# A change to a kernel

A Trainium2 kernel in raw Bass. Each change is traced through the code before it is run; then its result is given, and at the end why.

## The inputs

From the reference program:

~~~python
D_MODEL = 1024
BATCH = 1
SEQ = 256
DEPTH = 2
CONV_CH = D_MODEL // 2
CONV_WIDTH = 31
SB_HEADS = 8
SB_HEAD_DIM = 64
SB_WIDTH = SB_HEADS * SB_HEAD_DIM
Q_BLOCK = 128
EV_IN = 2 * CONV_CH + 3 * SB_WIDTH
EV_OUT_IN = CONV_CH + SB_WIDTH
LRU_WIDTH = D_MODEL
LRU_BLOCKS = 8
LRU_BLOCK_SIZE = LRU_WIDTH // LRU_BLOCKS
LRU_CONV_WIDTH = 4
LRU_C = 8.0
N_GROUPS = 4
EXPERTS_PER_GROUP = 4
N_EXPERTS = N_GROUPS * EXPERTS_PER_GROUP
TOP_K = 2
GROUP_SCORE_K = 2
D_FF_EXPERT = 512
MOE_BLOCK = 128
N_EVEN = (DEPTH + 1) // 2
N_ODD = DEPTH // 2
EPS = 1e-6
GRID_W = 64
CTX_LEN = 256
HEAD_DIM = 64
BLOCK = 128
WINDOW = 128
A_HEADS = 4
A_KV_HEADS = 2
B_HEADS = 4
B_KV_HEADS = 2
C_HEADS = 8
C_Q_RANK = 256
C_KV_RANK = 128
C_NOPE_DIM = 64
C_ROPE_DIM = 32
C_V_DIM = 64
D_MIX = (A_HEADS + B_HEADS) * HEAD_DIM + C_HEADS * C_V_DIM
D_FF = 4 * D_MODEL
ROPE_THETA = 10000.0
NORM_EPS = 1e-6
NEG_INF = -1e30
DEEPNORM_ALPHA = (2 * DEPTH) ** 0.25
DEEPNORM_BETA = (8 * DEPTH) ** -0.25
def setup_inputs(seed=0):
    out = dict(first_inputs(seed))
    for name, value in second_inputs(seed + 1).items():
        if name != "x":
            out[name + "_2"] = value
    return out
def setup_inputs(seed=0):
    import zlib
    import numpy as np
    out = dict(_drawn_inputs(seed))
    spreads = {}
    factors = {'ev_dw_b': 3.266,
     'ev_ln_g': 3.429,
     'ev_ln_b': 5.492,
     'ev_q_g': 2.865,
     'ev_k_g': 4.342,
     'od_conv_b': 2.675,
     'od_rg_b': 8.0,
     'od_ig_b': 4.665,
     'ctx_2': 6.501,
     'c_ctx_2': 2.748,
     'b_mod_2': 7.107,
     'sink_a_2': 64.0,
     'q_norm_b_2': 8.0,
     'k_norm_b_2': 8.0,
     'mla_q_norm_2': 8.0,
     'mla_kv_norm_2': 8.0,
     'w_uq_2': 5.377,
     'w_uk_2': 5.838}
    for name, (base, spread) in spreads.items():
        noise = np.random.default_rng([zlib.crc32(name.encode()), seed]).standard_normal(out[name].shape)
        drawn = base * np.exp(spread * noise) if base else spread * noise
        out[name] = __import__('jax').numpy.asarray(drawn.astype(out[name].dtype))
    for name, factor in factors.items():
        out[name] = (out[name] * factor).astype(out[name].dtype)
    return out
~~~

## The kernel

This version passes the check below. Parts that the changes do not touch are left out, as marked.

~~~python
import math
from collections import deque
from contextlib import ExitStack
import numpy as np
import concourse.bass as bass
from concourse import mybir
P = 128
CW = 2048
NSLOT = 8
NCHUNK = 24 * 4 + 1 + 14 + 13 + 2 * 96 + 2 * 44
CAP = 128
EPS = 1e-6
# ... lines 13 to 108 left out
        assert self.real or key not in self.at
# ... lines 110 to 113 left out
    def dve(self, *key):
        return self._name("dve", key)
    def act(self, *key):
        return self._name("act", key)
# ... lines 118 to 123 left out
    def wait_ge(self, eng, *key):
        if self.real:
            self._ge(eng, *self.at[key])
# ... lines 127 to 134 left out
    def __init__(self, banks, before=None):
# ... lines 136 to 145 left out
MUL, ADD, MAX, MIN, SUB = ALU.mult, ALU.add, ALU.max, ALU.min, ALU.subtract
WORK = 24640
MW = 2560
HEADS = (0, 2, 1, 3, 4, 6, 5, 7) + tuple(range(8, 16))
EXPERT = (("w1", 0), ("w3", 0), ("w1", 1), ("w3", 1), ("w2", 0), ("w2", 1))
def k8(ap, n):
    return ap.rearrange("p (k n) -> p k n", n=n)
def bc(ap, n):
    return ap.unsqueeze(1).broadcast_to([ap.shape[0], n, ap.shape[1]])
def build(nc, d):
    plan, freed = [], []
    with ExitStack() as ctx:
        big = [("HH", 8 * 512), ("XX", 8 * 512), ("work", WORK)] + [(f"ring{i}", CW) for i in range(NSLOT)]
        def sb(name, n):
            return ctx.enter_context(nc.sbuf_tensor(name, [P, n], F32))
        with ExitStack() as first:
            HHt, XXt, work, *ring = [first.enter_context(nc.sbuf_tensor(n, [P, w], F32)) for n, w in big]
        halves = {n: ctx.enter_context(nc.sbuf_tensor(n + "_halves", [P, w], R)) for n, w in big}
# ... lines 164 to 180 left out
        ring = [t[:, :] for t in ring] + [work[:, WORK - 5 * CW:WORK - 4 * CW]]
        XX = k8(XXt[:, :], 512)
        HH = k8(HHt[:, :], 512)
        X1, H1, O1 = XX[:, :, 0:256], HH[:, :, 0:256], HH[:, :, 256:512]
        sqw = k8(work[:, 0:2048], 256)
        rst, std = work[:, 2048:2304], work[:, 2304:2560]
# ... lines 187 to 193 left out
        def r_(ap):
            return halves[ap.tensor.name][:, ap.offset:ap.offset + ap.shape[1]]
        def f_(ap):
            return r_(ap).bitcast(F32)
        def area(start):
            at = [start]
            def wk(n):
                at[0] += n
                return work[:, at[0] - n:at[0]]
# ... lines 203 to 214 left out
        def ring_of(key):
            return ring[slot_of[key]]
# ... lines 217 to 231 left out
        class Modulation:
# ... lines 233 to 241 left out
            def pe_chunk(self, pe, g, k):
# ... lines 243 to 249 left out
                for t in range(4):
                    m = pe.matmul(bank[7][32 * t:32 * t + n, :], c, ring_of(key)[:, 512 * t:512 * t + 512], start=False, stop=k == 7,
                                  skip_group_check=True)
                m.then_inc(st.pe("used", key), 1)
            def act_rows(self, act, g, rows):
                self.st.wait_ge(act, "used", (self.which, self.l, 7, g))
                act.activation(rows[0:98], k8(bank[7][0:98, :], 256), ACT.Copy).then_inc(self.st.act("rows", g), 1)
# ... lines 257 to 291 left out
            def act(self, act, i):
                M, g, k = self.at(i)
                if k == 8:
                    M.act_rows(act, g, self.rows)
            def dve(self, dve, i):
                M, g, k = self.at(i)
                if k == 9:
                    M.dve_flush(dve, g)
                    if i + 1 < 10 * len(self.thirds):
                        M.wait_mod(dve, g)
                        M, g, _ = self.at(i + 1)
                        M.dve_zero(dve, g)
        class Dotted:
            def __init__(self, M, which, l, at, first):
                self.M, self.which, self.l, self.first = M, which, l, first
                self.cond, self.prod = [work[:, at + 1024 * i:at + 1024 * i + 1024] for i in range(2)], work[:, at + 2048:at + 3072]
# ... lines 308 to 316 left out
            def act(self, act, i):
                if i == self.first - 1:
                    st = self.M.st
                    loaded(act, ("conds",))
                    for q in range(2):
                        t = act.activation(self.cond[q], ring_of(("conds",))[:, 1024 * q:1024 * q + 1024], ACT.Silu)
                    t.then_inc(st.act("used", ("conds",)), 1)
            def dve(self, dve, i):
                i -= self.first
                if 0 <= i < 24:
                    M, st, key = self.M, self.M.st, (self.which, self.l, i)
                    loaded(dve, key)
                    st.wait_ge(dve, "used", ("conds",))
                    w = k8(ring_of(key), 1024)
                    before = ("column", 2 * i - 1, M.n((i - 1) // 8) - 1) if i else None
                    for a in range(2):
                        for q in range(M.n(i // 8)):
                            j = 2 * i + a
                            if before:
                                st.wait_ge(dve, *before)
                            t = dve.tensor_tensor_reduce(self.prod, w[:, a, :], self.cond[q], 1.0, par_(M.bias, j), MUL, ADD, M.mod[:, j, q:q + 1])
                            before = ("column", j, q)
                            t.then_inc(st.dve(*before), 1)
                    st.at["used", key] = st.at["mod", i // 8] = st.at[before]
# ... lines 341 to 344 left out
        class Norm:
# ... lines 346 to 363 left out
            def act(self, act, wait_x=None):
                st = self.st
                if self.summed is None:
                    for k in range(8):
                        wait_x(act, k)
                        act.activation(sqw[:, k, :], X1[:, k, :], ACT.Square).then_inc(st.act("square", k), 1)
                if self.next:
                    self.next.split_act(act, 0)
                    self.next.split_act(act, 1)
                self.summed.wait_ge(act, "sum") if self.summed else st.wait_ge(act, "sum")
                act.activation(std, self.sum, ACT.Sqrt, scale=1.0 / 1024, bias=EPS).then_inc(st.act("root"), 1)
                if self.bg:
                    for i in (*self.early, *self.late):
                        self.bg.act(act, i)
                st.wait_ge(act, "m1")
                for g in sorted(set(self.need)):
                    self.M.wait_mod(act, g)
                for k in range(0, 8, 2):
                    st.wait_ge(act, "n", k)
                    act.activation(H1[:, k, :], sqw[:, k, :], ACT.Identity, scale=m1t[:, k:k + 1],
                                   bias=self.M.mod[:, self.s0 + k, 0:1]).then_inc(st.act("h", k), 1)
# ... lines 385 to 389 left out
            def dve(self, dve):
                st, s0, mod = self.st, self.s0, self.M.mod
                if 0 in self.early:
                    self.bg.begin(dve)
                if not self.own:
                    self.dve_gain(dve)
                if self.next:
                    self.next.split_dve(dve, 0)
                    self.next.split_dve(dve, 1)
                st.wait_ge(dve, "root")
                dve.reciprocal(rst, std).then_inc(st.dve("rs"), 1)
                st.wait_ge(dve, "rs")
                for k in range(8):
                    dve.tensor_tensor(sqw[:, k, :], X1[:, k, :], rst, MUL).then_inc(st.dve("n", k), 1)
                if 0 in self.early:
                    for i in (*self.early, *self.late):
                        self.bg.dve(dve, i)
                if self.own:
                    self.dve_gain(dve)
                st.wait_ge(dve, "m1")
                for k in range(1, 8, 2):
                    st.wait_ge(dve, "n", k)
                    dve.tensor_scalar(H1[:, k, :], sqw[:, k, :], m1t[:, k:k + 1], mod[:, s0 + k, 0:1], MUL, ADD).then_inc(st.dve("h", k), 1)
# ... lines 413 to 415 left out
        class Even:
            def __init__(self, bg):
                self.st, self.bg = stage("even"), bg
                wk, _ = area(MW)
# ... lines 420 to 444 left out
            def pe(self, pe, norm):
                st = self.st
                norm.wait_h(pe)
                for j in range(10):
                    key = ("evin", j)
                    w = k8(ring_of(key), 256)
# ... lines 451 to 518 left out
            def act(self, act):
# ... lines 520 to 532 left out
                for j in (8, 9):
                    self.bg.act(act, j)
                    st.wait_ge(act, "used", ("evin", j))
                    act.activation(self.vt[:, :, 256 * (j - 8):256 * (j - 8) + 256], self.pv(j), ACT.Copy).then_inc(st.act("evicted", ("p", j)), 1)
                for i in range(12):
# ... lines 538 to 553 left out
                    if i >= 4 and i % 2:
# ... lines 555 to 557 left out
                        act.activation(O1[:, 4 + c, :], bank[self.o.of["o", c][0]][:, 0:256], ACT.Copy).then_inc(st.act("evicted", ("o", c)), 1)
                        st.wait_ge(act, "evicted", ("o", c))
                        self.next.high_x(act, 4 + c)
                for j in range(2):
                    self.next.split_act(act, j)
# ... lines 563 to 573 left out
                for j in range(2, 4):
                    self.next.split_act(act, j)
# ... lines 576 to 612 left out
            def dve(self, dve):
# ... lines 614 to 670 left out
                for j in range(2):
                    self.next.split_dve(dve, j)
# ... lines 673 to 675 left out
                dve.tensor_tensor(cv, cv, bc(mu, 4), SUB).then_inc(st.dve("centred"), 1)
# ... lines 677 to 682 left out
                for s in range(34, 38):
                    self.bg.dve(dve, s)
                for c in range(4):
                    self.next.low_x(dve, c)
                for j in range(2, 4):
                    self.next.split_dve(dve, j)
        class Out:
            def __init__(self, name, key, M, bg, first):
                self.st, self.key, self.M, self.bg, self.first = stage(name), key, M, bg, first
                self.ro = Rota(list(range(6)))
                self.high = [work[:, WORK - CW * (i + 1):WORK - CW * i] for i in (3, 2, 1, 0)]
                self.X = [k8(halves["HH"][:, :], 512)[:, :, 256 * i:256 * i + 256] for i in range(2)]
                for j in range(4):
                    chunk(self.st, key, j)
                    self.ro.take("p", j)
                    bg.plan(first + j)
            def split_act(self, act, j):
                key = (self.key, j)
                loaded(act, key)
                act.activation(r_(self.high[j]), ring_of(key), ACT.Copy).then_inc(self.st.act("high", j), 1)
            def split_dve(self, dve, j):
                w = ring_of((self.key, j))
                self.st.wait_ge(dve, "high", j)
                dve.tensor_tensor(r_(w), w, r_(self.high[j]).bitcast(F32), SUB).then_inc(self.st.dve("low", j), 1)
            def high_x(self, act, k):
                act.activation(self.X[0][:, k, :], O1[:, k, :], ACT.Copy).then_inc(self.st.act("xh", k), 1)
            def low_x(self, dve, k):
                self.st.wait_ge(dve, "xh", k)
                dve.tensor_tensor(self.X[1][:, k, :], O1[:, k, :], self.X[0][:, k, :].bitcast(F32), SUB).then_inc(self.st.dve("xl", k), 1)
            def pe(self, pe):
                st = self.st
                def squares(m):
                    st.wait_ge(pe, "square", m)
                    return pe.matmul(bank[6][:, 0:256], ones, sqw[:, m, :], start=m == 0, stop=m == 7)
                xh, xl = self.X
                for j in range(4):
                    key = (self.key, j)
                    wh, wl = k8(r_(self.high[j]), 256), k8(r_(ring_of(key)), 256)
                    b = bank_of(pe, st, self.ro, "p", j)
                    st.wait_ge(pe, "low", j)
                    for m in range(2):
                        for n, k in enumerate(self.rows):
                            st.wait_ge(pe, "xl", k)
                            c = slice(P * m, P * m + P)
                            t = mm3(pe, b[:, 256 * m:256 * m + 256], (wh[:, k, c], wl[:, k, c]), (xh[:, k, :], xl[:, k, :]), n == 0, n == 7)
                    t.then_inc(st.pe("used", key), 1)
                    self.bg.pe(pe, self.first + j)
                    if j > 0:
# ... lines 731 to 734 left out
            def dve(self, dve):
                st, mod = self.st, self.M.mod
                for j in range(4):
                    self.M.wait_mod(dve, 1)
                    st.wait_ge(dve, "used", (self.key, j))
                    b = bank[self.ro.of["p", j][0]]
                    for m in range(2):
                        o = 2 * j + m
                        dve.scalar_tensor_tensor(out=X1[:, o, :], in0=b[:, 256 * m:256 * m + 256], scalar=mod[:, 16 + o, 0:1], in1=X1[:, o, :],
                                                 op0=MUL, op1=ADD).then_inc(st.dve("x", o), 1)
                        if m == 1:
                            st.at["evicted", ("p", j)] = st.at["x", o]
                        st.wait_ge(dve, "x", o)
                        dve.tensor_tensor(sqw[:, o, :], X1[:, o, :], X1[:, o, :], MUL).then_inc(st.dve("square", o), 1)
                    self.bg.dve(dve, self.first + j)
            def act(self, act):
                for j in range(4):
                    self.bg.act(act, self.first + j)
            def wait_ge(self, eng, key):
                self.st.wait_ge(eng, key)
        class Moe:
            def __init__(self, l, bg, M, first, n):
                self.l, self.st, self.more, self.bg, self.M, self.next = l, stage(f"moe{l}"), stage(f"more{l}"), bg, M, None
                self.steps = range(first - 4, first), range(first, first + n), range(first + n, 10 * len(bg.thirds))
                wk, at = area(MW)
                self.rows = [k8(f_(work[:, 0:2048]), 1024), k8(halves["HH"][:, :].bitcast(F32), 512)]
                self.rowsr = [k8(r_(work[:, 0:2048]), 1024), k8(halves["HH"][:, :], 512)]
                self.sl = work[:, 2048:2560]
# ... lines 763 to 772 left out
                assert at[0] <= WORK - 5 * CW
                self.buf = [work[:, WORK - CW * (i + 1):WORK - CW * i] for i in range(4)]
                self.high = [k8(r_(b), 256) for b in self.buf]
                at = self.xg[2][0].offset
                self.more_w = [k8(work[:, at:at + CW], 256), HH[:, :, 256:512]]
# ... lines 778 to 846 left out
            def high_of(self, i):
                return self.high[self.nth[i] % len(self.high)]
            def split_act(self, act, *which):
                st, n = self.st, len(self.high)
                for i in which:
                    key, nth = self.w[i], self.nth[i]
                    loaded(act, key)
                    if nth >= n:
                        st.wait_ge(act, "used", self.w[self.cut[nth - n]])
                    act.activation(self.high_of(i), k8(ring_of(key), 256), ACT.Copy).then_inc(st.act("high", i), 1)
            def split_dve(self, dve, *which):
                st = self.st
                for i in which:
                    w = ring_of(self.w[i])
                    st.wait_ge(dve, "high", i)
                    dve.tensor_tensor(k8(r_(w), 256), k8(w, 256), self.high_of(i).bitcast(F32), SUB).then_inc(st.dve("low", i), 1)
            def weight(self, i):
                return self.high_of(i), k8(r_(ring_of(self.w[i])), 256)
# ... lines 865 to 905 left out
            def pe_alone(self, pe, t, g, b, left, first, last):
                st, (i,) = self.st, self.group[t][g]
                right = self.weight(i)
                st.wait_ge(pe, "low", i)
# ... lines 910 to 914 left out
            def pe_both(self, pe, t, g, b, left, first, last):
# ... lines 916 to 918 left out
                for k in range(4):
                    for h, i in enumerate(self.group[t][g]):
                        c = slice(CAP // 2 * h, CAP // 2 * h + CAP // 2)
                        m = pe.matmul(b[c, :], left[:, k, c], ring_of(self.w[i])[:, 512 * k:512 * k + 512], start=first and k == 0, stop=last and k == 3,
# ... lines 923 to 1055 left out
            def act_spread(self, act, st, ro, e, pt, g):
# ... lines 1057 to 1062 left out
                act.activation(r_(pt), b[:, 0:256], ACT.Copy).then_inc(st.act("PT", e), 1)
                n = CAP // len(ROUNDS[e]) if st is self.st else CAP
                for h in range(CAP // n):
                    c = slice(n * h, n * h + n)
                    t = act.activation(g[c, 0:1], b[c, 256 + h:257 + h], ACT.Copy)
# ... lines 1068 to 1073 left out
            def act_y(self, act, st, ro, e, j, used, g):
# ... lines 1075 to 1079 left out
                act.activation(r_(self.yg[0][:, c]), bank[ro.of["down", e, j][0]][:, :], ACT.Copy, scale=g[:, 0:1]).then_inc(st.act("yh", e, j), 1)
# ... lines 1081 to 1083 left out
            def act_fill(self, act, p, half, i):
# ... lines 1085 to 1087 left out
                act.activation(to, b, ACT.Copy).then_inc(st.act("evicted", ("fill", p, half, i)), 1)
            def act(self, act):
                st, ro = self.st, self.ro
                self.split_act(act, 0, 1)
                st.wait_ge(act, "logits")
                act.activation(self.sc, bank[4][:, 0:32], ACT.Sigmoid).then_inc(st.act("scores"), 1)
                for i in range(4):
                    a, h = divmod(i, 2)
                    st.wait_ge(act, "rows", i)
                    act.activation(self.rowsr[0][:, a, 512 * h:512 * h + 512], bank[ro.of["rows", i][0]][:, :], ACT.Copy).then_inc(st.act("rows high", i), 1)
# ... lines 1098 to 1107 left out
                self.split_act(act, 2, 3)
                for e in range(NR + 1):
                    n = self.ahead(e)
                    if e > 0:
                        self.split_act(act, *self.due(e, 0))
# ... lines 1113 to 1116 left out
                        if self.shared(e - 1):
                            act.activation(self.aT[0], b, ACT.Copy).then_inc(st.act("evicted", ("turn", e - 1)), 1)
                        else:
                            act.activation(r_(self.aT[0]), b, ACT.Copy).then_inc(st.act("ah", e - 1), 1)
                    if e == NR and self.next:
                        st.wait_ge(act, *self.used(NR - 1, 5))
                        self.next.split_act(act, 0)
                        self.next.split_act(act, 1)
                    if e < NR:
                        self.act_silu(act, st, ro, e, self.used(e, 1)[1])
                    if 0 < e < NR:
                        self.split_act(act, *self.due(e, 1))
# ... lines 1129 to 1132 left out
                    if e == 0:
                        self.split_act(act, *range(4, AHEAD))
                    else:
                        self.split_act(act, *self.due(e, 2))
                    if n:
                        self.act_fill(act, *n, 1)
                    self.split_act(act, *self.due(e, 0 if e == 0 else 3))
# ... lines 1140 to 1143 left out
                    self.split_act(act, *self.due(e, 1 if e == 0 else 4))
# ... lines 1145 to 1148 left out
                    if e == 0:
                        self.split_act(act, *self.due(0, 2))
                        self.split_act(act, *self.due(0, 3))
                    else:
                        self.split_act(act, *self.due(e, 5))
# ... lines 1154 to 1175 left out
            def pick(self, dve, p):
# ... lines 1177 to 1180 left out
                st.wait_ge(dve, "place halves")
# ... lines 1182 to 1193 left out
            def dve_y(self, dve, st, ro, e, j, g):
                c = slice(512 * j, 512 * j + 512)
                st.wait_ge(dve, "yh", e, j)
                dve.scalar_tensor_tensor(out=r_(self.yg[1][:, c]), in0=bank[ro.of["down", e, j][0]][:, :], scalar=g[:, 0:1],
                                         in1=r_(self.yg[0][:, c]).bitcast(F32), op0=MUL, op1=SUB).then_inc(st.dve("evicted", ("down", e, j)), 1)
# ... lines 1199 to 1255 left out
            def add_halves(self, dve, t, j):
# ... lines 1257 to 1260 left out
                high, low = [k8(f_(a), 256)[:, :, c] for a in self.xg[(2 * (t // 2) + j) % 3]]
                dve.tensor_tensor(self.whole(t, j), high, low, ADD).then_inc(st.dve("whole", t, j), 1)
            def order(self, dve):
# ... lines 1264 to 1266 left out
                dve.scalar_tensor_tensor(out=key, in0=bank[5][:, 32:48], scalar=16.0, in1=con_("down"), op0=MUL, op1=ADD).then_inc(st.dve("keys"), 1)
                st.wait_ge(dve, "keys")
# ... lines 1269 to 1279 left out
                dve.tensor_tensor(out, out, bc(con_("shift"), 2), SUB).then_inc(st.dve("place halves"), 1)
# ... lines 1281 to 1299 left out
            def dve(self, dve, end):
# ... lines 1301 to 1303 left out
                self.split_dve(dve, 0, 1)
# ... lines 1305 to 1308 left out
                for i in range(4):
                    a, h = divmod(i, 2)
                    b = 4 * a + 2 * h
                    st.wait_ge(dve, "rows high", i)
                    dve.tensor_tensor(self.rowsr[1][:, b:b + 2, 0:256], k8(bank[ro.of["rows", i][0]][:, :], 256),
                                      k8(self.rows[0][:, a, 512 * h:512 * h + 512], 256), SUB).then_inc(st.dve("evicted", ("rows", i)), 1)
# ... lines 1315 to 1326 left out
                self.split_dve(dve, 2, 3)
                for e in range(NR + 1):
                    if e > 1:
                        self.dve_y(dve, st, ro, e - 2, 1, self.g[e % 2])
                        self.split_dve(dve, *self.due(e - 1, 5))
                    if e < NR and self.shared(e):
                        self.add_halves(dve, e, 1)
                    if e > 0 and not self.shared(e - 1):
                        st.wait_ge(dve, "ah", e - 1)
                        dve.tensor_tensor(r_(self.aT[1]), bank[ro.of["turn", e - 1][0]][:, :], r_(self.aT[0]).bitcast(F32),
                                          SUB).then_inc(st.dve("evicted", ("turn", e - 1)), 1)
                    if e < NR - 2 and e % 2 == 0:
                        self.pick(dve, e // 2 + 1)
                    if e == 0:
                        self.dve_times(dve, st, ro, 0, self.used(0, 3)[1])
                        self.split_dve(dve, *range(4, AHEAD))
                    for g in range(3):
                        self.split_dve(dve, *self.due(e, g))
                    if e == NR and self.next:
                        for k in range(8):
                            self.next.low_x(dve, self.next.st.dve, k, 1)
                        self.next.split_dve(dve, 0)
                        self.next.split_dve(dve, 1)
                    if 0 < e < NR:
                        self.dve_times(dve, st, ro, e, self.used(e, 3)[1])
                    self.split_dve(dve, *self.due(e, 3))
                    if e > 0:
                        self.dve_y(dve, st, ro, e - 1, 0, self.g[(e - 1) % 2])
                        self.split_dve(dve, *self.due(e, 4))
# ... lines 1356 to 1396 left out
                        self.dve_y(dve, st, ro, e, j, self.g[0])
        regs = {}
        class Odd:
            def __init__(self, bg, first):
                self.st, self.bg, self.steps = stage("odd"), bg, range(first, first + 8)
                wk, _ = area(MW)
                self.xp = k8(wk(8 * 259), 259)
# ... lines 1404 to 1411 stand in the diff
                    chunk(self.st, "odin", j)
                    self.ro.take("p", j)
                    bg.plan(self.steps[j - 4])
                chunk(self.st, "rgig")
                for n in range(8):
                    self.ro.take("g", n)
                for j in range(4):
# ... lines 1419 to 1423 left out
            def split_act(self, act, n):
                st, key = self.st, self.keys[n]
                loaded(act, key)
                if n in (4, 5, 6):
                    st.wait_ge(act, "used", self.keys[n - 4])
                act.activation(self.high[n], k8(ring_of(key), 256), ACT.Copy).then_inc(st.act("high", n), 1)
            def split_dve(self, dve, n):
                st, w = self.st, ring_of(self.keys[n])
                st.wait_ge(dve, "high", n)
                dve.tensor_tensor(k8(r_(w), 256), k8(w, 256), self.high[n].bitcast(F32), SUB).then_inc(st.dve("low", n), 1)
            def pe_half(self, pe, j):
                st, key = self.st, ("odin", j)
                n = self.keys.index(key)
                (xh, xl), wh, wl = self.X, self.high[n], k8(r_(ring_of(key)), 256)
                b = bank_of(pe, st, self.ro, "p", j)
                st.wait_ge(pe, "low", n)
                for m in range(2):
                    for k in range(8):
                        st.wait_ge(pe, "xl", k)
                        c = slice(P * m, P * m + P)
                        t = mm3(pe, b[:, 256 * m:256 * m + 256], (wh[:, k, c], wl[:, k, c]), (xh[:, k, :], xl[:, k, :]), k == 0, k == 7)
                t.then_inc(st.pe("used", key), 1)
            def pe(self, pe, norm):
# ... lines 1447 to 1450 left out
                w = k8(ring_of(("rgig",)), 128)
# ... lines 1452 to 1461 left out
            def act(self, act):
# ... lines 1463 to 1468 left out
                for k in range(8):
                    norm2.st.wait_ge(act, "h", k)
                    act.activation(self.X[0][:, k, :], H1[:, k, :], ACT.Copy).then_inc(st.act("xh", k), 1)
                self.split_act(act, 2)
                for j in range(4, 8):
                    c = 2 * (j % 4)
                    if j == 4:
                        self.split_act(act, 3)
                    st.wait_ge(act, "used", ("odin", j))
# ... lines 1478 to 1484 stand in the diff
                    b = bank[self.ro.of["g", n][0]]
# ... lines 1486 to 1491 stand in the diff
                    st.wait_ge(act, "r", n)
                    act.activation(self.th[:, n, :], self.rr[:, n, :], ACT.Tanh, scale=ls8[:, n:n + 1]).then_inc(st.act("tanh", n), 1)
                    act.activation(self.rr[:, n, :], self.rr[:, n, :], ACT.Exp, scale=ls8[:, n:n + 1]).then_inc(st.act("a", n), 1)
                st.wait_ge(act, "one less square")
                act.activation(self.th, self.th, ACT.Sqrt, scale=-1.0).then_inc(st.act("mult"), 1)
                for j in range(4):
                    st.wait_ge(act, "used", ("odin", j))
                    act.activation(self.yb[:, 2 * j:2 * j + 2, :], self.pv(j), ACT.Gelu_apprx_tanh).then_inc(st.act("evicted", ("p", j)), 1)
                    if j:
# ... lines 1501 to 1503 left out
                        out1.split_act(act, j - 1)
# ... lines 1505 to 1507 left out
                out1.split_act(act, 3)
            def dve(self, dve):
# ... lines 1510 to 1514 left out
                for k in range(8):
                    st.wait_ge(dve, "xh", k)
                    dve.tensor_tensor(self.X[1][:, k, :], H1[:, k, :], self.X[0][:, k, :].bitcast(F32), SUB).then_inc(st.dve("xl", k), 1)
                self.split_dve(dve, 2)
# ... lines 1519 to 1545 left out
                self.split_dve(dve, 3)
                for n in range(8):
                    if n % 2 and n > 1:
                        self.split_dve(dve, 4 + n // 2 - 1)
                    st.wait_ge(dve, "evicted", ("p", 4 + n // 2))
                    dve.tensor_scalar(xc[:, n, :], xp[:, n, 0:256], par_("odw", 4 * n), par_("odb", n), MUL, ADD).then_inc(st.dve("tap", n, 0), 1)
                    for q in range(1, 4):
# ... lines 1553 to 1563 stand in the diff
                    st.wait_ge(dve, "a", n)
                dve.tensor_tensor(sqw, self.rr, self.rr, MUL).then_inc(st.dve("aa"), 1)
                st.wait_ge(dve, "aa")
                def flat(ap):
                    return ap.rearrange("p c n -> p (c n)")
                dve.scalar_tensor_tensor(out=flat(self.th), in0=flat(sqw), scalar=1.0, in1=flat(self.th), op0=ADD, op1=MUL).then_inc(st.dve("one less square"), 1)
                st.wait_ge(dve, "mult")
# ... lines 1571 to 1577 stand in the diff
                    st.wait_ge(dve, "evicted", ("p", n // 2))
                    dve.tensor_tensor(O1[:, n, :], xc[:, n, :], self.yb[:, n, :], MUL).then_inc(st.dve("o", n), 1)
                    if n > 1 and n % 2:
                        out1.low_x(dve, n - 3)
                        out1.low_x(dve, n - 2)
                    if n in (5, 7):
                        out1.split_dve(dve, n // 2 - 2)
                for n in (6, 7):
                    out1.low_x(dve, n)
                out1.split_dve(dve, 2)
                out1.split_dve(dve, 3)
        class Mix:
            def __init__(self, l, M, bg):
# ... lines 1591 to 1604 left out
                self.X = (work[:, 4096:8192], HHt[:, :])
                tail = work[:, WORK - CW:WORK]
                after = work[:, WORK - 2 * CW:WORK - CW]
                free = [work[:, 8192 + CW * i:8192 + CW * i + CW] for i in range(2)]
                self.wbuf = [tail, after, free[0], free[1], tail, free[0]]
# ... lines 1610 to 1615 left out
                self.buf2 = [work[:, WORK - CW * (i + 1):WORK - CW * i] for i in range(3)]
# ... lines 1617 to 1619 left out
                self.pT = [work[:, WORK - 3 * CW + 512 * i:WORK - 3 * CW + 512 * i + 512] for i in range(4)]
                assert at[0] <= WORK - 3 * CW
# ... lines 1622 to 1694 left out
            def cut_w(self, i):
                return [k8(r_(a), 256) for a in (self.wbuf[i], ring_of(self.win[i]))]
# ... lines 1697 to 1703 left out
            def split_act(self, act, i):
                if i < 6:
                    st = self.st
                    loaded(act, self.win[i])
                    if i >= 4:
                        st.wait_ge(act, "used", self.win[(0, 2)[i - 4]])
                    act.activation(r_(self.wbuf[i]), ring_of(self.win[i]), ACT.Copy).then_inc(st.act("high", i), 1)
            def split_dve(self, dve, i):
                if i < 6:
                    st = self.st
                    st.wait_ge(dve, "high", i)
                    dve.tensor_tensor(r_(ring_of(self.win[i])), ring_of(self.win[i]), r_(self.wbuf[i]).bitcast(F32), SUB).then_inc(st.dve("low", i), 1)
            def h_slice(self, k, q):
                return slice(512 * k + 256 * q, 512 * k + 256 * q + 256)
            def high_x(self, act, k, q):
                st, c = self.st, self.h_slice(k, q)
                st.wait_ge(act, "h", k, q)
                act.activation(r_(self.X[0][:, c]), self.X[1][:, c], ACT.Copy).then_inc(st.act("xh", k, q), 1)
            def low_x(self, eng, name, k, q):
                st, c = self.st, self.h_slice(k, q)
                st.wait_ge(eng, "xh", k, q)
                eng.tensor_tensor(r_(self.X[1][:, c]), self.X[1][:, c], r_(self.X[0][:, c]).bitcast(F32), SUB).then_inc(name("xl", k, q), 1)
            def pool(self, pool):
# ... lines 1727 to 1732 left out
                pool.tensor_copy(self.rows32(self.kC), bc(self.rows32(self.kr), 8)).then_inc(st.pool("shared keys"), 1)
            def ready(self, pe, i):
                st = self.st
                st.wait_ge(pe, "low", i)
            def pe_proj(self, pe, *tiles):
# ... lines 1738 to 1742 left out
                for k in range(8):
                    for b, (name, w, m, n) in zip(bs, tiles):
                        for q in range(n // 256):
                            st.wait_ge(pe, "xl", k, q)
                        wh, wl = self.cut_w(w)
                        c = slice(P * m, P * m + P)
                        t = mm3(pe, b[:, 0:n], (wh[:, k, c], wl[:, k, c]), (xh[:, k, 0:n], xl[:, k, 0:n]), k == 0, k == 7)
# ... lines 1750 to 1785 left out
            def pe(self, pe):
                st, l, NQ = self.st, self.l, self.n
                self.pe_proj(pe, *[ev[1:] for ev in self.events if ev[0] == "proj" and ev[2] < 2])
                for ev in self.events:
# ... lines 1790 to 1794 left out
                    elif ev[0] == "uq":
                        h, key = ev[1], ("uq", l)
                        w = k8(ring_of(key)[:, 0:1536], 768)
# ... lines 1798 to 1803 left out
                    elif ev[0] == "uk":
# ... lines 1805 to 1808 left out
                        mms(pe, b[0:64, :], [(ring_of(key)[:, 64 * h:64 * h + 64], self.ckv)]).then_inc(st.pe("uk", h), 1)
                    elif ev[0] == "uv":
                        i, key = ev[1], ("ukv", l)
                        b = bank_of(pe, st, self.ro, "uv", i)
                        mms(pe, b[:, :], [(self.ckv[:, P * i:P * i + P], ring_of(key)[:, 512:1024])]).then_inc(st.pe("uv", i), 1)
# ... lines 1814 to 1828 left out
            def pe_scores(self, pe, u):
# ... lines 1830 to 1840 left out
                else:
# ... lines 1842 to 1844 left out
                    st.wait_ge(pe, "shared keys")
# ... lines 1846 to 1876 left out
            def act_part(self, act, name, part):
# ... lines 1878 to 1882 left out
                if part == 0:
# ... lines 1884 to 1893 left out
                    elif name == "kr":
                        rr = slice(64, 96)
                        act.activation(self.kr[rr, :], b[rr, :], ACT.Copy).then_inc(st.act("copied", name), 1)
                        st.at["evicted", (name, 0)] = st.at["copied", name]
                    elif name[0] == "v":
                        act.activation(t1, b[:, :], ACT.Copy).then_inc(st.act("copied", name), 1)
                        st.at["evicted", (name, 0)] = st.at["copied", name]
                    else:
                        act.activation(self.dst(name)[:, 0:n], b[:, 0:n], ACT.Copy, scale=0.125 if name[0] == "q" else 1.0).then_inc(st.act("copied", name), 1)
                        st.at["evicted", (name, 0)] = st.at["copied", name]
                elif part == 1:
# ... lines 1905 to 1908 left out
                    elif name[0] == "v":
                        st.wait_ge(act, "turned", name)
                        act.activation(self.dst(name), b2[:, :].rearrange("p (i n) -> p i n", i=4), ACT.Copy).then_inc(st.act("evicted", (name, 1)), 1)
# ... lines 1912 to 1914 left out
            def act(self, act):
                st, NQ = self.st, self.n
                for ev in self.events:
                    if ev[0] == "proj":
                        if ev[3] == 1:
                            self.split_act(act, ev[2] + 3)
                    elif ev[0] == "part":
                        self.act_part(act, *ev[1:])
                    elif ev[0] == "uq":
                        h = ev[1]
                        st.wait_ge(act, "uq", h)
                        act.activation(self.qC[0:96, h, 0:NQ], bank[self.ro.of["uq", h][0]][0:96, 0:NQ], ACT.Copy,
                                       scale=96.0 ** -0.5).then_inc(st.act("evicted", ("uq", h)), 1)
                    elif ev[0] == "uk" and ev[1] % 2 == 0:
                        h = ev[1]
                        st.wait_ge(act, "uk", h)
                        act.activation(self.kC[0:64, h, :], bank[self.ro.of["uk", h][0]][0:64, :], ACT.Copy).then_inc(st.act("evicted", ("uk", h)), 1)
                    elif ev[0] == "uv":
                        i = ev[1]
                        st.wait_ge(act, "uv", i)
                        act.activation(self.vC[:, i, :], bank[self.ro.of["uv", i][0]][:, :], ACT.Copy).then_inc(st.act("evicted", ("uv", i)), 1)
                self.scratch_free(act)
                for i in range(len(self.units) // 2 + 1):
                    if i in (3, 5):
                        self.ffn.split_act(act, i // 4)
                    for u in self.pair(i):
                        self.act_rest(act, u)
                    for u in self.pair(i):
                        self.act_exp(act, u)
                    for u in self.pair(i - 1):
                        n = self.heads(u)[2]
                        st.wait_ge(act, "turned", u)
                        if u >= 4:
                            st.wait_ge(act, "o", u // 2 * 2 - 4)
                        act.activation(self.pT[u % 4][:, 0:n], bank[self.T.of["t", u][0]][:, 0:n], ACT.Copy).then_inc(st.act("evicted", ("t", u)), 1)
            def act_rest(self, act, u):
                st = self.st
                q, h, n, k0 = self.heads(u)
                if h < 4 and q < 2:
                    st.wait_ge(act, "masked", u)
                    act.activation(self.sc[self.kept(u)][:, 256:512], bank[self.S.of["s", u][0]][:, 256:512], ACT.Copy).then_inc(st.act("evicted", ("s", u)), 1)
# ... lines 1956 to 1974 left out
            def scratch_free(self, eng):
# ... lines 1976 to 1982 left out
                st.wait_ge(eng, "shared keys")
# ... lines 1984 to 1998 left out
            def dve_h(self, dve, k, q):
                c = slice(256 * q, 256 * q + 256)
                dve.tensor_scalar(HH[:, k, c], XX[:, k, c], self.gain[:, k, q:q + 1], self.bias[:, k, q:q + 1], MUL, ADD).then_inc(self.st.dve("h", k, q), 1)
# ... lines 2002 to 2052 left out
            def dve(self, dve):
                st, l = self.st, self.l
                dve.tensor_scalar(small[:, 0:1], par_(f"qn{l}"), 0.125, None, MUL).then_inc(st.dve("gq"), 1)
                for ev in self.events:
                    if ev[0] == "proj":
                        if ev[3] == 1:
                            self.split_dve(dve, ev[2] + 3)
# ... lines 2060 to 2081 left out
                for i in range(len(self.units) // 2 + 2):
                    if i in (4, 6):
                        self.ffn.split_dve(dve, i // 5)
                    for u in self.pair(i):
                        self.dve_most(dve, u)
                    if i >= 2:
# ... lines 2088 to 2090 left out
                        dve.tensor_copy(HH[:, c, 128 * q:128 * q + 128], bank[self.O.of["o", u][0]][:, 0:128]).then_inc(st.dve("evicted", ("o", u)), 1)
# ... lines 2092 to 2120 left out
        class Ffn:
            def __init__(self, mix):
# ... lines 2123 to 2128 left out
                self.tmp = [work[:, 5120 + 512 * i:5632 + 512 * i] for i in range(2)]
                self.O = (work[:, 8192:12288], HHt[:, :])
# ... lines 2131 to 2134 left out
                assert at[0] <= WORK - 3 * CW
                self.X = (self.Hh, HHt[:, :])
                self.mu, self.rs = self.rl
                self.dev = k8(work[:, 0:4096], 512)
# ... lines 2139 to 2164 left out
            def split_act(self, act, i):
                if i < len(self.w):
                    st = self.st
                    loaded(act, self.w[i])
                    if i >= 3:
                        st.wait_ge(act, "used", self.w[i - 3])
                    act.activation(r_(self.buf[i % 3]), ring_of(self.w[i]), ACT.Copy).then_inc(st.act("high", i), 1)
            def split_dve(self, dve, i):
                if i < len(self.w):
                    st = self.st
                    st.wait_ge(dve, "high", i)
                    dve.tensor_tensor(r_(ring_of(self.w[i])), ring_of(self.w[i]), r_(self.buf[i % 3]).bitcast(F32), SUB).then_inc(st.dve("low", i), 1)
            def weight(self, i, c):
                return [k8(r_(a), c) for a in (self.buf[i % 3], ring_of(self.w[i]))]
# ... lines 2179 to 2194 left out
            def pe(self, pe):
                st, n = self.st, self.n
                oh, ol = [k8(r_(a), 512) for a in self.O]
                for j in range(4):
                    wh, wl = self.weight(j, 256)
                    for m in range(2):
                        o, c = 2 * j + m, slice(P * m, P * m + P)
                        b = bank_of(pe, st, self.ro, "out", o)
                        st.wait_ge(pe, "low", j)
                        for k in range(8):
                            st.wait_ge(pe, "ol", k)
                            t = mm3(pe, b[:, 0:n], (wh[:, k, c], wl[:, k, c]), (oh[:, k, 0:n], ol[:, k, 0:n]), k == 0, k == 7)
# ... lines 2207 to 2214 left out
                for name, f in self.mix.order:
                    for j in range(2):
                        st.wait_ge(pe, "low", i)
                        if (name, f) == ("fc1", 0):
                            if j == 0:
                                st.wait_ge(pe, "low", i + 1)
# ... lines 2221 to 2231 left out
            def pe_fc1(self, pe, f, js, i):
# ... lines 2233 to 2235 left out
                for k in range(8) if len(js) == 2 else (None,):
                    for j, m, b in tiles:
                        c, (wh, wl) = slice(P * m, P * m + P), self.weight(i + j - js[0], 256)
# ... lines 2239 to 2245 left out
            def pe_fc2(self, pe, f, j, i):
                st, n = self.st, self.n
                fh, fl = [k8(r_(a), 512) for a in self.Fs[f % 2]]
                wh, wl = self.weight(i, 512)
# ... lines 2250 to 2268 left out
            def act(self, act):
                st, n, mod = self.st, self.n, self.M.mod
                for k in range(8):
                    c = slice(512 * k, 512 * k + n)
                    self.mix.st.wait_end(act, "dve", "pe")
                    act.activation(r_(self.O[0][:, c]), self.O[1][:, c], ACT.Copy).then_inc(st.act("oh", k), 1)
# ... lines 2275 to 2286 left out
                for k in range(8):
                    c = slice(512 * k, 512 * k + n)
                    st.wait_ge(act, "h", k)
                    act.activation(r_(self.X[0][:, c]), self.X[1][:, c], ACT.Copy).then_inc(st.act("xh", k), 1)
# ... lines 2291 to 2311 left out
            def act_relu(self, act, f, m):
# ... lines 2313 to 2323 left out
                act.activation(r_(self.Fs[f % 2][0][:, c]), s[:, 0:n], ACT.Copy).then_inc(st.act("fh", f, m), 1)
            def dve_norm(self, dve, v):
# ... lines 2326 to 2329 left out
                for k in range(8):
                    dve.tensor_tensor(XX[:, k, 0:n], XX[:, k, 0:n], self.mu[:, 0:n], SUB).then_inc(st.dve("centred", v, k), 1)
# ... lines 2332 to 2356 left out
            def dve(self, dve):
                st, n, mod = self.st, self.n, self.M.mod
                for k in range(8):
                    c = slice(512 * k, 512 * k + n)
                    st.wait_ge(dve, "oh", k)
                    dve.tensor_tensor(r_(self.O[1][:, c]), self.O[1][:, c], r_(self.O[0][:, c]).bitcast(F32), SUB).then_inc(st.dve("ol", k), 1)
# ... lines 2363 to 2405 left out
            def dve_square(self, dve, f, m):
# ... lines 2407 to 2412 left out
                dve.tensor_tensor(r_(self.Fs[f % 2][1][:, c]), s[:, 0:n], r_(self.Fs[f % 2][0][:, c]).bitcast(F32), SUB).then_inc(st.dve("fl", f, m), 1)
# ... lines 2414 to 2425 left out
            def pool(self, pool):
                st, n = self.st, self.n
                for k in range(8):
                    c = slice(512 * k, 512 * k + n)
                    st.wait_ge(pool, "xh", k)
                    pool.tensor_tensor(r_(self.X[1][:, c]), self.X[1][:, c], r_(self.X[0][:, c]).bitcast(F32), SUB).then_inc(st.pool("xl", k), 1)
# ... lines 2432 to 2475 left out
        def sync_program(sp):
            sp.dma_start(par[:, :], d["par"]).then_inc(s_par, 16)
            sp.dma_start(con[:, 0:256], d["con"][:, 0:256]).then_inc(s_ones, 16)
            for i, key in enumerate(plan):
# ... lines 2480 to 2492 left out
                sp.dma_start(ring_of(key), d["ws"][weights_of(sp, key)]).then_inc(slot_sem[slot_of[key]], 16)
# ... lines 2494 to 2569 left out
        for st in stages.values():
# ... lines 2571 to 2587 left out
    return sorted(place, key=place.get)
# ... lines 2589 to 2596 left out
    X = {k: f(v) for k, v in x.items()}
# ... lines 2598 to 2643 left out
    for i, key in enumerate(plan):
# ... lines 2645 to 2699 left out
~~~

## The check

Each version is built for the chip and then run in the instruction-level simulator with its race detector on. The run must end, and the outputs must be finite and agree with the reference within bounds. A version can fail by a data race, a semaphore race, a deadlock, NaN or inf, wrong values, a read of memory that it has not written, or a refusal by the build. The simulator fills memory that was never written with NaN and refuses most reads of bytes that still belong to an earlier tile.

## Change 1, to the kernel above

~~~diff
--- before.py
+++ after.py
@@ -1404,8 +1404,7 @@
                 self.yb, self.xc, self.rr, self.ii, self.th = [k8(wk(2048), 256) for _ in range(5)]
                 self.keys = [("odin", j) for j in (4, 5, 6, 7, 0, 1, 2, 3)]
                 a, b, c = [work[:, WORK - CW * i:WORK - CW * i + CW] for i in (4, 3, 2)]
-                free = k8(halves["HH"][:, :], 512)[:, :, 256:512]
-                self.high = [k8(r_(x), 256) for x in (a, b, c, work[:, 0:CW], a, b, c)] + [free]
+                self.high = [k8(r_(x), 256) for x in (a, b, c, work[:, 0:CW], a, b, c, work[:, MW:MW + CW])]
                 self.X = k8(r_(work[:, WORK - CW:WORK]), 256), k8(halves["HH"][:, :], 512)[:, :, 0:256]
                 self.ro = Rota(list(range(7)))
                 for j in range(4, 8):
@@ -1478,7 +1477,6 @@
                     act.activation(self.xp[:, c:c + 2, 3:259], self.pv(j), ACT.Copy).then_inc(st.act("evicted", ("p", j)), 1)
                     if j < 7:
                         self.split_act(act, j)
-                self.split_act(act, 7)
                 for i in self.steps:
                     self.bg.act(act, i)
                 for n in range(8):
@@ -1486,6 +1484,7 @@
                     st.wait_ge(act, "gates", n)
                     act.activation(self.rr[:, n, :], b[:, 0:256], ACT.Sigmoid, bias=par_("rgb", n)).then_inc(st.act("r", n), 1)
                     act.activation(self.ii[:, n, :], b[:, 256:512], ACT.Sigmoid, bias=par_("igb", n)).then_inc(st.act("evicted", ("g", n)), 1)
+                self.split_act(act, 7)
                 st.wait_ge(act, "ls8")
                 ls8 = sm(10)
                 for n in range(8):
@@ -1553,11 +1552,11 @@
                         st.wait_ge(dve, "tap", n, q - 1)
                         dve.scalar_tensor_tensor(out=xc[:, n, :], in0=xp[:, n, q:q + 256], scalar=par_("odw", 4 * n + q), in1=xc[:, n, :],
                                                  op0=MUL, op1=ADD).then_inc(st.dve("tap", n, q) if q < 3 else st.dve("xc", n), 1)
-                self.split_dve(dve, 7)
                 for n in range(8):
                     st.wait_ge(dve, "evicted", ("g", n))
                     st.wait_ge(dve, "xc", n)
                 dve.tensor_tensor(self.ii, self.ii, xc, MUL).then_inc(st.dve("ix"), 1)
+                self.split_dve(dve, 7)
                 for i in self.steps:
                     self.bg.dve(dve, i)
                 for n in range(8):
@@ -1571,7 +1570,6 @@
                 st.wait_ge(dve, "ix")
                 dve.tensor_tensor(self.ii, self.ii, self.th, MUL).then_inc(st.dve("b"), 1)
                 st.wait_ge(dve, "b")
-                st.wait_ge(dve, "used", self.keys[7])
                 for n in range(8):
                     dve.tensor_tensor_scan(xc[:, n, :], self.rr[:, n, :], self.ii[:, n, :], 0.0, MUL, ADD).then_inc(st.dve("scan", n), 1)
                     st.wait_ge(dve, "scan", n)
~~~

### Trace

1. Hunks in order.
   - `self.high[7]` moves from `halves["HH"]` columns 256:512 of each k to `work[:, MW:MW + CW]`, columns 2560:4608.
   - ACT's `self.split_act(act, 7)` moves from before the `self.steps` and gate loops to after the sigmoids.
   - DVE's `self.split_dve(dve, 7)` moves from after the taps to after the `ix` multiply.
   - DVE loses `st.wait_ge(dve, "used", self.keys[7])`, where `keys[7]` is `("odin", 3)`.

2. What owns 2560:4608? `xp` is `wk(8 * 259)`, so 2072 columns, 2560:4632. The five arrays follow: yb 4632:6680, xc 6680:8728, rr 8728:10776, ii 10776:12824, th 12824:14872. The new operand needs 2048 columns, so it lies wholly inside `xp` and short of `yb`. It stays in SBUF, as a legal `r_` view of `work` written by ACT and read by DVE and PE.

3. Are the tap reads of `xp` finished before ACT overwrites it? Each tap n waits on the tap before it, and the last increments `"xc", n`. For n=0, 3 and 7 ACT waits on `"gates", n` before its sigmoids, and the moved split follows n=7. The PE gate lines are left out. The gates are computed from the convolved `xc`, so PE's dependence on `"xc", n` would carry the order, though the printed lines do not show that wait.

4. Does the new DVE position deadlock? DVE waits on evicted g 0..7 and xc 0..7, issues `ix`, then waits on `"high", 7`. ACT issues that copy after the same g evictions and waits only on its load and earlier work. It needs neither `ls8` nor `"a"` first. The chunk plan puts `rgig` ahead of odin 0..3, which suggests the gates precede `pe_half(3)`; the PE order itself is left out. No cycle appears in the printed lines.

5. `pe_half(3)` still waits on `"low", 7`, and `split_dve` still waits on `"high", 7`. The producer and consumer of the relocated weight half therefore agree.

6. What did the removed wait protect directly? DVE writes `O1[:, n, :]`, which is HH 256:512, the old location of `high[7]`. With that buffer gone from HH, `pe_half(3)` no longer reads 256:512, and this direct hazard has disappeared.

7. Did it protect anything indirectly? `self.X` in `Odd` has its low half at `halves["HH"]` columns 0:256. Every `pe_half(j)` reads `xl[:, k, :]` for k=0..7, including j=2 and 3. `Out.X[0]` is that same HH 0:256 region, and `high_x` writes it: `act.activation(self.X[0][:, k, :], O1[:, k, :], ACT.Copy)`.

8. When does ACT call `high_x`? The calls sit in omitted lines, but DVE constrains them. `out1.low_x(dve, n - 3)` at n=3 waits on `"xh", 0`, and xh 0 must come after o 0 because it copies `O1[:, 0]`. The gap of three lines under `if j:`, just before `out1.split_act(act, j - 1)`, fits waits on o(2j-2), o(2j-1) with their copies.

9. First trip: at j=1 ACT has waited on used odin 0 and 1. DVE's o 0 needs scan 0 and `"evicted", ("p", 0)`, hence used odin 0, but not used odin 2 or 3; o 1 is alike. Formerly all scans came after used odin 3, so o 0 carried PE's completion of every `xl` read to ACT. Now `high_x(0)` may write HH[:, 0, 0:256] while PE reads it for odin 2 or 3.

10. Does another edge restore it? `"mult"` comes from ACT before its odin loop. `"low", 7` only starts `pe_half(3)`. `high_x` itself has no wait. Middle trip j=2 knows used odin 2, leaving odin 3 unordered; at j=3 ACT has waited on used odin 3, so those copies are safe. The engines run independently: the Trainium skill's architecture page says they synchronize only through semaphores, so program text on ACT does not hold PE back.

11. `low_x` writes `Out.X[1]`, HH 256:512, which PE's `Odd` work no longer reads. That closes it. Removing the wait therefore exposes 0:256 only.

12. Ranking: the `xp` reuse appears ordered through the gates, and no deadlock is visible. The missing edge between PE's reads of HH 0:256 in odin 2 and 3 and ACT's `high_x` writes is met first. One reservation is that the `high_x` call lines are unseen. The forecast is a data race.

Verdict before the run: it fails with a data race (chance of passing: 12 in 100).

### Result

The version failed with a data race.

~~~text
RaceCondition: Single-core race (core 0)
WRITE(HH_halves) without proper synchronization with prior op READ(HH_halves) which is PE instruction #2107, but this WRITE is only synchronized with PE instructions through #2029.
Prior Instruction I-6280 :  PE Matmult out=[dt.float32@bank1_set+256:[[512, 128], [1, 256]]] in=[dt.float32r@HH_halves_set:[[4096, 128], [1, 256]], dt.float32r@work_halves_set+2688:[[24640, 128], [1, 128]]] start_tensor_calc=False stop_tensor_calc=False tile_size=(128, 128) tile_position=(0, 0) 
Current Instruction I-19730 : ACT Activation wait:S[s_odd_dve]>=78 out=[dt.float32r@HH_halves_set:[[4096, 128], [1, 256]]] in=[dt.float32@HH_set+256:[[4096, 128], [1, 256]], 0, 1, 0] func=ActivationFunctionType.Copy  update:S[s_out1_act]++1
~~~

## Trying a fix

Steps 7 to 9 found it. PE #2107 reads `HH_halves` offset 0, `xl` for k=0; `work_halves`+2688 is MW+128, so this is `pe_half(3)`, m=1. ACT I-19730 is `high_x(0)`; its `s_odd_dve`>=78 wait orders PE only through #2029.

~~~diff
--- before.py
+++ after.py
@@ -1497,4 +1497,6 @@
                     st.wait_ge(act, "used", ("odin", j))
                     act.activation(self.yb[:, 2 * j:2 * j + 2, :], self.pv(j), ACT.Gelu_apprx_tanh).then_inc(st.act("evicted", ("p", j)), 1)
+                    if j == 1:
+                        st.wait_ge(act, "used", self.keys[7])
                     if j:
                         for n in range(2 * j - 2, 2 * j):
~~~

ACT now waits for `("odin", 3)` before the first likely `high_x` calls under `if j:`, so every PE read of HH 0:256 precedes them. DVE's scans stay free of that wait. No cycle is visible: banks for p 0 to 3 follow g 1 to 4, already evicted, and ACT has issued `"high", 7`. The remaining risk is a hidden race on `work[:, MW:MW + CW]`, where the gates' waits are left out. Chance of passing: 88 in 100.

The patched version passed the check.

The run confirms that the new wait orders the copy after `pe_half(3)`; it was not run on a chip. The patch cures the fault but gives up overlap: `out1.split_act(act, 0)` and the j=2 Gelu also wait. "DVE's scans stay free of that wait" holds for scans 0 to 3 only, since `low_x(0)` at n=3 waits on `"xh", 0`. The bank order and `high_x` placement rested on left-out lines.

## Why change 1 failed

A wait on a PE instruction protects everything that the awaited work and the PE work before it have read, not only the buffer for which the wait was written. Before the change, `st.wait_ge(dve, "used", self.keys[7])` held every scan, hence every `"o", n`, and through `"o"` the copies of `high_x`. A chip would be harmed too: engines synchronize only through semaphores, so PE could multiply by overwritten `xl` values.

The trace in hindsight. The forecast was right. Step 7 found the second duty of the removed wait, and steps 9 and 10 followed it to ACT's copy.

Step 8 rested on left-out lines for where `high_x` is called; the message confirms the unordered copy, and the patched version's pass fits calls after the new wait. Step 3 relied on an unseen PE gate wait. The patched version keeps `high[7]` over `xp`, and its clean run reports no race or deadlock, which settles the doubts of steps 3 and 4 for the simulator only. The `("odin", 2)` overlap of step 9 was not reported separately; the wait on `("odin", 3)` covers it as well.

To carry over. When a buffer is moved and the wait that guarded it is deleted, list everything that the awaited PE work and the PE work before it read or write, not just the moved buffer, and check which later accesses, on the waiting engine or on any other, were ordered only through that wait.
